# A change to a kernel

A Trainium2 kernel in raw Bass. Each change is traced through the code before it is run; then its result is given, and at the end why.

## The inputs

From the reference program:

~~~python
D_MODEL = 1024
BATCH = 1
SEQ = 512
DEPTH = 1
GRID_W = 64
CTX_LEN = 256
DA_HEADS = 4
DA_HEAD_DIM = 64
DA_V_DIM = 2 * DA_HEAD_DIM
DA_WIDTH = DA_HEADS * DA_V_DIM
HG_HEADS = 4
HG_HEAD_DIM = 128
HG_WIDTH = HG_HEADS * HG_HEAD_DIM
MIX_WIDTH = DA_WIDTH + HG_WIDTH
IN_WIDTH = 3 * DA_WIDTH + 5 * HG_WIDTH
SPLITS = (DA_WIDTH, 2 * DA_WIDTH, 3 * DA_WIDTH, 3 * DA_WIDTH + HG_WIDTH,
          3 * DA_WIDTH + 2 * HG_WIDTH, 3 * DA_WIDTH + 3 * HG_WIDTH, 3 * DA_WIDTH + 4 * HG_WIDTH)
CTX_KV_END = 3 * DA_WIDTH + 3 * HG_WIDTH
CTX_SPLITS = (DA_WIDTH, 2 * DA_WIDTH, 2 * DA_WIDTH + HG_WIDTH, 2 * DA_WIDTH + 2 * HG_WIDTH)
CHUNK = 64
Q_BLOCK = 128
N_EXPERTS = 16
CAPACITY_FACTOR = 2
EXPERT_FF = 1024
ROPE_THETA = 10000.0
NORM_EPS = 1e-6
N_MIXERS = 3
N_LAYERS_A = len(range(0, DEPTH, N_MIXERS))
N_LAYERS_B = len(range(1, DEPTH, N_MIXERS))
N_LAYERS_C = len(range(2, DEPTH, N_MIXERS))
RMS_EPS = 1e-6
D_FF = 4 * D_MODEL
CONV_W = 4
GDN_DK = 128
GDN_DV = 128
def setup_inputs(seed=0):
    out = dict(first_inputs(seed))
    for name, value in second_inputs(seed + 1).items():
        if name != "x":
            out[name + "_2"] = value
    return out
def setup_inputs(seed=0):
    import zlib
    import numpy as np
    out = dict(_drawn_inputs(seed))
    spreads = {}
    factors = {'norm_post_ffn': 3.047,
     'norm_mix_g_2': 3.326,
     'norm_mlp_g_2': 11.962,
     'gdn_o_norm_g_2': 18.12,
     'final_norm_g_2': 7.689}
    for name, (base, spread) in spreads.items():
        noise = np.random.default_rng([zlib.crc32(name.encode()), seed]).standard_normal(out[name].shape)
        drawn = base * np.exp(spread * noise) if base else spread * noise
        out[name] = jnp.asarray(drawn.astype(out[name].dtype))
    for name, factor in factors.items():
        out[name] = (out[name] * factor).astype(out[name].dtype)
    return out
~~~

## The kernel

This version passes the check below. Parts that the changes do not touch are left out, as marked.

~~~python
import math
import numpy as np
import concourse.bass as bass
import concourse.mybir as mybir
F32 = mybir.dt.float32
F32R = mybir.dt.float32r
U8 = mybir.dt.uint8
ALU = mybir.AluOpType
ACT = mybir.ActivationFunctionType
AX = mybir.AxisListType
P = 128
D = 1024
KD = D // P
T = 512
TC = 256
TT = T // P
# ... lines 17 to 19 left out
COLS = 512
# ... lines 21 to 25 left out
EXPERTS = 16
# ... lines 27 to 31 left out
LEVELS = [1, 2, 4, 8, 16, 32, 64]
KB = 1024
# ... lines 34 to 37 left out
S_ADA, S_IN, S_REST, S_OUT, S_EXP, S_GIN, S_GOUT, S_MLP, S_END = 0, 4, 12, 20, 22, 118, 126, 128, 144
RING = 4
def shape_constants():
    i = np.arange(P)
    ident = np.eye(P, dtype=np.float32)
# ... lines 43 to 49 left out
    after = (i[:, None] > i[None, :]).astype(np.float32)
# ... lines 51 to 58 left out
    table = np.concatenate([ident, rot, upto, after, np.cos(ang), np.sin(ang), slot, slot_col], axis=1)
# ... lines 60 to 65 left out
    half = P // 2
# ... lines 67 to 75 left out
def allocate(nc):
# ... lines 77 to 81 left out
    m.table = place("table", [P, TABLE], 64 * KB)
    m.ident = m.table[:, 0:P]
    m.rot = m.table[:, P:2 * P]
    m.upto = m.table[:, 2 * P:3 * P]
    m.after = m.table[:, 3 * P:4 * P]
# ... lines 87 to 107 left out
    m.gate2 = place("gate2", [P, D], at + 4 * KB)
    at += 8 * KB
    m.eps = place("eps", [P, 1], at)
# ... lines 111 to 114 left out
    def arena(name, shape, kb, dtype=F32):
        size = int(np.prod(shape[1:])) * (1 if dtype == U8 else 4)
        assert kb * KB + size <= 122 * KB + 0, name
        return place(name, shape, work + int(kb * KB), dtype)
    def scratch(name, shape, kb, dtype=F32):
        return place(name, shape, kb * KB, dtype)
    def small(name, shape, at, dtype=F32):
        return place(name, shape, gates + at, dtype)
    m.arena, m.scratch, m.small = arena, scratch, small
    m.bank = nc.alloc_psum_tensor("bank", [P, 8, COLS], F32)
# ... lines 125 to 160 left out
def stream(eng, m, I, first, last, freed=None):
# ... lines 162 to 165 left out
def slab_wait(eng, m, s):
    eng.wait_ge(m.slab_loaded[slot_of(s)], 16 * loads_of(s))
def slab_part(m, s, i, by_rows):
    w = m.ring[:, slot_of(s)]
    return w[:, 2 * i:2 * i + 2, :] if by_rows else w[:, :, i * P:(i + 1) * P]
# ... lines 171 to 173 left out
def shaped(part, by_rows):
    return part[:, :].rearrange("p (k n) -> p k n", n=COLS if by_rows else P)
def product3(pe, out, a, b, start, stop):
    for i, (x, y) in enumerate(((a[0], b[0]), (a[0], b[1]), (a[1], b[0]))):
        mm = pe.matmul(out, x, y, start=(start and i == 0), stop=(stop and i == 2))
# ... lines 179 to 186 left out
def modulation(nc, m, I):
# ... lines 188 to 194 left out
    xn = m.xn1
# ... lines 196 to 199 left out
    bank = m.bank
# ... lines 201 to 216 left out
    with nc.Block() as block:
# ... lines 218 to 234 left out
        def _(pool):
            pool.memset(sc[:, :, :], 0.0).then_inc(silu_zero, 1)
            pool.memset(m.eps[:, :], EPS).then_inc(consts_set, 1)
            pool.memset(m.ones[:, :], 1.0).then_inc(consts_set, 1)
            pool.wait_ge(masks_in, 16)
            pool.tensor_copy(m.masks[:, :, :].rearrange("p n q -> p (n q)"), wide_masks[:, 0:full])
            pool.tensor_copy(m.near_masks[:, :, :].rearrange("p n q -> p (n q)"), wide_masks[:, full:])
# ... lines 242 to 270 left out
        def _(dve):
# ... lines 272 to 287 left out
            cols = bank[:, 2, :].rearrange("p (j g r) -> p g j r", j=4, r=32)[:, :, :, 0:2]
# ... lines 289 to 293 left out
def hidden_transposed(nc, m, I):
    bank, hT, xn = m.bank, m.hT, m.xn1
    turned = m.sem("h_turned")
# ... lines 297 to 311 left out
        def _(dve):
            for k in range(KD):
                dve.wait_ge(turned, k + 1)
                dve.tensor_scalar(hT[:, k, TC:TA], bank[:, 2 * (k % 4), :], m.a1[:, k, 0:1], m.mod[:, k, 0:1],
                                  ALU.mult, ALU.add).then_inc(lat_out, 1)
        @block.scalar
        def _(act):
            for k in range(KD):
                act.wait_ge(turned, k + 1)
                act.activation(hT[:, k, 0:TC], bank[:, 2 * (k % 4) + 1, 0:TC], ACT.Identity,
                               scale=m.a1[:, k, 1:2], bias=m.mod[:, k, 1:2]).then_inc(ctx_out, 1)
def project_in(nc, m, I):
    bank = m.bank
# ... lines 325 to 327 left out
    NB = len(bufs)
# ... lines 329 to 354 left out
    w_hi, w_lo = m.sem("in_w_hi_ready"), m.sem("in_w_lo_ready")
# ... lines 356 to 360 left out
    sig_out, dve_gate = m.sem("hg_sig_out"), m.sem("hg_gate_out")
    gates = [u for u in range(len(units)) if kinds[u] == "gate"]
    tmp = m.arena("rot_sin", [P, 2, T], 88)
    turned, by_cos, by_sin = m.sem("rot_turned"), m.sem("rot_by_cos"), m.sem("rot_by_sin")
# ... lines 365 to 389 left out
    with nc.Block() as block:
        @block.sync
        def _(sp):
            for n, name in enumerate(("q1", "k1", "q2", "k2")):
                sp.dma_start(lv[:, n, :], I["da_lambda_" + name].partition_broadcast(P)).then_inc(lam_in, 16)
            stream(sp, m, I, S_IN + 2, S_IN + 8, lambda s: (w_lo, 4 * (s - S_IN + 1)))
        @block.tensor
        def _(pe):
# ... lines 398 to 403 left out
            for q, (s, i, by_rows, made) in enumerate(quarters):
                pe.wait_ge(w_lo, q + 1)
                hi, lo = [shaped(b, by_rows) for b in bufs[q % NB]]
# ... lines 407 to 430 left out
        def _(pool):
            for r, u in enumerate(turns):
                pool.wait_ge(turned, r + 1)
                pool.tensor_tensor(turn_of(u), turn_of(u), m.cos, ALU.mult).then_inc(by_cos, 1)
        @block.scalar
        def _(act):
            def leading(q):
                s, i, by_rows, _ = quarters[q]
                slab_wait(act, m, s)
                if q >= NB:
                    act.wait_ge(*used(q - NB))
                act.activation(shaped(bufs[q % NB][0], by_rows), slab_part(m, s, i, by_rows), ACT.Copy).then_inc(w_hi, 1)
# ... lines 443 to 467 left out
        def _(dve):
            def rest(q):
                s, i, by_rows, _ = quarters[q]
                dve.wait_ge(w_hi, q + 1)
                hi, lo = [shaped(b, by_rows) for b in bufs[q % NB]]
                dve.tensor_tensor(lo, slab_part(m, s, i, by_rows), hi, ALU.subtract).then_inc(w_lo, 1)
# ... lines 474 to 523 left out
def attention(nc, m, I):
    bank, q, k, v, out = m.bank, m.proj["qT"], m.proj["kT"], m.proj["v"], m.mix_da
    SCALE = HD ** -0.5
    units = [(h, t) for h in range(HEADS) for t in range(TT)]
    N = len(units)
# ... lines 529 to 532 left out
    st = m.arena("softmax_stats", [P, 5, N, 2], 119)
# ... lines 534 to 541 left out
    turned = m.sem("diff_turned")
# ... lines 543 to 550 left out
    with nc.Block() as block:
        @block.sync
        def _(sp):
            stream(sp, m, I, S_REST, S_REST + 2)
        @block.tensor
        def _(pe):
            def turn(w):
# ... lines 558 to 648 left out
    bank, q, hv = m.bank, m.proj["hqT"], m.proj["hv"]
# ... lines 650 to 708 left out
        def _(pool):
            pool.memset(bias[:, :, :], 0.0).then_inc(bias_set, 1)
            pool.memset(norm[:, :, :], 1.0).then_inc(bias_set, 1)
# ... lines 712 to 862 left out
def mix_outputs(nc, m, I):
    bank, hv, hg, da = m.bank, m.proj["hv"], m.proj["hg"], m.mix_da
# ... lines 865 to 873 left out
    o_ready, squared, summed, rooted, inverse, scaled = [
# ... lines 875 to 882 left out
    with nc.Block() as block:
        @block.sync
        def _(sp):
            sp.dma_start(w[:, 0:1], I["da_subln"].rearrange("o p -> p o")).then_inc(weights_in, 16)
            sp.dma_start(w[:, 1:2], I["hg_norm"].rearrange("o p -> p o")).then_inc(weights_in, 16)
            sp.dma_start(m.vecs[:, V_PREFFN:V_PREFFN + KD].rearrange("p (r j) -> p r j", r=2),
                         I["norm_pre_ffn"][0, :].rearrange("(r p j) -> p r j", r=2, j=4)).then_inc(quarter_in, 16)
            sp.wait_ge(weights_in, 32)
# ... lines 891 to 927 left out
        def _(dve):
# ... lines 929 to 951 left out
            for b in range(2):
                g = 2 - 2 * b
                cols = bank[:, TT + b, :].rearrange("p (j g r) -> p g j r", j=4, r=32)[:, g:g + 2, :, 0]
# ... lines 955 to 959 left out
def turn_features(nc, m, tag, sources, dst, scale=None, shift=None, loads=None):
    bank = m.bank
    turned = m.sem(f"{tag}_turned")
# ... lines 963 to 966 left out
            def _(sp):
                loads(sp)
        @block.tensor
        def _(pe):
            for k, tiles in enumerate(sources):
                for t, src in enumerate(tiles):
                    mm = pe.transpose(bank[:, k, t * P:(t + 1) * P], src, m.ident)
                mm.then_inc(turned, 1)
# ... lines 975 to 1000 left out
def norm_steps(m, tag, x, xn, st, gate=None, gated=None, weight=None, quarters=False):
    bank = m.bank
    n = Shared()
    n.ready, n.squared, n.rooted, n.inverse, n.gated, n.added = [
        m.sem(f"{tag}_{s}") for s in ("ready", "squared", "rooted", "inverse", "gated", "added")]
    n.summed = m.sem(f"{tag}_summed")
    n.squared2, n.rooted2, n.inverse2, n.scaled, n.scaled_act, n.turned = [
        m.sem(f"{tag}_{s}") for s in ("squared2", "rooted2", "inverse2", "scaled", "scaled_act", "turned")]
    def total(t):
        return bank[:, 2 * t:2 * t + 2, :].rearrange("p a n -> p (a n)")
    def part(t, i):
        cols = slice(i * COLS, (i + 1) * COLS)
# ... lines 1013 to 1016 left out
    def cols(i):
        return slice(i * COLS, (i + 1) * COLS)
    def act_first(act, t):
        for i in range(2):
            act.wait_ge(n.ready, 2 * t + i + 1)
            act.activation(xn[:, t, cols(i)], bank[:, 2 * t + i, :], ACT.Square, accum_out=st[:, i, t:t + 1]).then_inc(n.squared, 1)
        act.wait_ge(n.summed, t + 1)
        act.activation(st[:, 3, t:t + 1], st[:, 2, t:t + 1], ACT.Sqrt, bias=m.eps[:, :], scale=1.0 / D).then_inc(n.rooted, 1)
    def act_second(act, t):
        act.wait_ge(n.added, t + 1)
        act.activation(xn[:, t, :], x[:, t, :], ACT.Square, accum_out=st[:, 5, t:t + 1]).then_inc(n.squared2, 1)
        act.wait_ge(n.squared2, t + 1)
        act.activation(st[:, 6, t:t + 1], st[:, 5, t:t + 1], ACT.Sqrt, bias=m.eps[:, :], scale=1.0 / D).then_inc(n.rooted2, 1)
        if weight is None:
            src, dst = part(t, 1)
            act.wait_ge(n.inverse2, t + 1)
            act.activation(dst, src, ACT.Copy, scale=st[:, 7, t:t + 1]).then_inc(n.scaled_act, 1)
    def dve_gate(dve, t):
        for i in range(2):
            dve.wait_ge(n.squared, 2 * t + i + 1)
            if i:
                dve.tensor_tensor(st[:, 2, t:t + 1], st[:, 0, t:t + 1], st[:, 1, t:t + 1], ALU.add).then_inc(n.summed, 1)
            dve.tensor_tensor(gated(t)[:, cols(i)], bank[:, 2 * t + i, :], gate[:, cols(i)], ALU.mult).then_inc(n.gated, 1)
    def dve_add(dve, t):
# ... lines 1041 to 1050 left out
    def dve_second(dve, t):
# ... lines 1052 to 1060 left out
    def turn(pe, t):
        pe.wait_ge(n.scaled, t + 1)
        if weight is None:
            pe.wait_ge(n.scaled_act, t + 1)
        for k in range(KD):
            mm = pe.transpose(bank[:, 2 * t + k // 4, (k % 4) * P:(k % 4 + 1) * P], xn[:, t, k * P:(k + 1) * P], m.ident)
            if k % 4 == 3:
                mm.then_inc(n.turned, 1)
    n.act_first, n.act_second, n.dve_gate, n.dve_add, n.dve_second, n.turn = act_first, act_second, dve_gate, dve_add, dve_second, turn
    return n
def split_steps(m, tag, turned, parts):
    bank = m.bank
    n = Shared()
    n.hi_out, n.lo_out = m.sem(f"{tag}_hi_out"), m.sem(f"{tag}_lo_out")
# ... lines 1075 to 1078 left out
    def act_hi(act, t):
        for i in range(2):
            act.wait_ge(turned, 2 * t + i + 1)
            act.activation(place(parts[0], t, i), source(t, i), ACT.Copy).then_inc(n.hi_out, 1)
    def dve_lo(dve, t):
        for i in range(2):
            dve.wait_ge(n.hi_out, 2 * t + i + 1)
            dve.tensor_tensor(place(parts[1], t, i), source(t, i), place(parts[0], t, i), ALU.subtract).then_inc(n.lo_out, 1)
    n.act_hi, n.dve_lo = act_hi, dve_lo
    return n
AHEAD = 4
def ahead_product(pe, m, u, w, h, cols):
    for k in range(KD):
        mm = product3(pe, m.bank[:, u, cols], (w[0][:, k, :], w[1][:, k, :]), (h[0][:, k, cols], h[1][:, k, cols]),
                      k == 0, k == KD - 1)
    return mm
def project_out(nc, m, I):
    bank = m.bank
# ... lines 1097 to 1104 left out
    st = m.arena("out1_stats", [P, 8, TT], 102)
    n = norm_steps(m, "out1", m.x, m.xn2, st, m.gate1, lambda t: gated[:, t % 2, :], quarters=True)
    h_act, h_dve = m.sem("h2_by_act"), m.sem("h2_by_dve")
    with nc.Block() as block:
# ... lines 1109 to 1123 left out
        def _(pool):
            pool.memset(m.w_router[:, :, :], 0.0).then_inc(zeroed, 1)
        @block.tensor
        def _(pe):
# ... lines 1128 to 1142 left out
            for t in range(TT):
                for half in range(2):
                    slab_wait(pe, m, S_OUT + half)
# ... lines 1146 to 1148 left out
                    mm.then_inc(n.ready, 1)
# ... lines 1150 to 1160 left out
        def _(act):
            def take(t):
                act.wait_ge(n.turned, 2 * t + 1)
# ... lines 1164 to 1167 left out
            def take_parts(t):
                act.wait_ge(parts_ready, t + 1)
                act.activation(partial[:, t % 2, :], bank[:, 1, t * P:(t + 1) * P], ACT.Copy).then_inc(parts_out, 1)
# ... lines 1171 to 1180 left out
        def _(dve):
            def take(t):
                dve.wait_ge(n.turned, 2 * t + 2)
# ... lines 1184 to 1187 left out
            dve.tensor_reduce(fold[:, :], m.ident.rearrange("p (g n) -> p n g", g=4)[:, 0:EXPERTS, :], AX.X, ALU.add).then_inc(fold_ready, 1)
            dve.wait_ge(x_in, 16)
            for t in range(TT):
                if t:
                    take(t - 1)
                n.dve_gate(dve, t)
                n.dve_add(dve, t)
                n.dve_second(dve, t)
            take(TT - 1)
def route(nc, m, I):
    bank = m.bank
    E = EXPERTS
# ... lines 1200 to 1202 left out
    st = m.arena("router_stats", [P, 3, TT], 82.5)
# ... lines 1204 to 1215 left out
    m.mix_norm_in = m.sem("mix_norm_in")
    with nc.Block() as block:
        @block.sync
        def _(sp):
            stream(sp, m, I, S_EXP + 4, S_EXP + 5)
            sp.wait_ge(m.x_kept, 16 * TT)
            stream(sp, m, I, S_EXP + 3, S_EXP + 4)
            stream(sp, m, I, S_EXP + 8, S_EXP + 9)
            sp.dma_start(m.table[:, 4 * P:4 * P + 2 * T], I["norm_mix_g_2"][0:1, :].partition_broadcast(P)).then_inc(m.mix_norm_in, 16)
        @block.tensor
        def _(pe):
            pe.wait_ge(aff_ready, 1)
            for t in range(TT):
                mm = pe.transpose(bank[0:E, 1, t * P:(t + 1) * P], aff[:, t, :], m.ident)
            mm.then_inc(aff_turned, 1)
            pe.wait_ge(place_ready, 1)
            for t in range(TT):
                mm = pe.transpose(bank[:, 2, t * E:(t + 1) * E], place[:, t * P:(t + 1) * P], m.ident[0:E, 0:E])
            mm.then_inc(place_turned, 1)
        @block.scalar
        def _(act):
            act.wait_ge(logit_less, 1)
            act.activation(ex[:, :, :], lg[:, :, :], ACT.Exp).then_inc(expd, 1)
        @block.vector
        def _(dve):
# ... lines 1241 to 1243 left out
            link(dve.tensor_reduce(st[:, 0, :], raw, AX.X, ALU.max))
            dve.tensor_tensor(lg[:, :, :], raw, st[:, 0, :].unsqueeze(2).to_broadcast([P, TT, E]), ALU.subtract).then_inc(logit_less, 1)
            dve.wait_ge(expd, 1)
            link(dve.tensor_reduce(st[:, 1, :], ex[:, :, :], AX.X, ALU.add))
            link(dve.reciprocal(st[:, 2, :], st[:, 1, :]))
            dve.tensor_tensor(aff[:, :, :], ex[:, :, :], st[:, 2, :].unsqueeze(2).to_broadcast([P, TT, E]), ALU.mult).then_inc(aff_ready, 1)
# ... lines 1250 to 1253 left out
                link(dve.match_replace(left[:, :], top[:, :], left[:, :], -1.0))
            link(dve.tensor_scalar(chosen[:, :], left[:, :], 0.0, None, ALU.is_lt))
            link(dve.tensor_tensor_scan(place[:, :], ones[:, :], chosen[:, :], 0.0, ALU.mult, ALU.add))
# ... lines 1257 to 1262 stand in the diff
    PAIRS = EXPERTS // 2
    xin = m.arena("xinT", [P, KD, P], 94)
    sig = m.arena("gate_sig", [P, COLS], 98)
# ... lines 1266 to 1283 left out
    y_hi = m.sem("expert_out_hi_ready")
    y_lo = m.sem("expert_out_lo_ready")
    spread_out = m.sem("pair_spread_out")
# ... lines 1287 to 1294 stand in the diff
    with nc.Block() as block:
        @block.sync
        def _(sp):
            stream(sp, m, I, S_EXP + SLOTS + 1, S_GIN + 2, used)
# ... lines 1299 to 1304 stand in the diff
                pe.wait_ge(onehot_ready, i + 1)
                if i >= 2:
                    pe.wait_ge(summed, NS * (i - 1))
# ... lines 1308 to 1312 left out
                for t in range(TT):
                    pe.transpose(bank[:, 2, t * P:(t + 1) * P], m.onehot[:, t, :], m.ident)
# ... lines 1315 to 1318 left out
            def up_product(e, name, b, part_ready, ready):
                for r in range(2):
                    s = at[name, e, r]
                    slab_wait(pe, m, s)
# ... lines 1323 to 1327 left out
                    mm.then_inc(ready if r else part_ready, 1)
            def turn_hidden(e):
                pe.wait_ge(hid_ready, e + 1)
                for c in range(4):
                    mm = pe.transpose(bank[:, 6, c * P:(c + 1) * P], hid[:, c * P:(c + 1) * P], m.ident)
                mm.then_inc(hid_turned, 1)
            def down_product(e):
                pe.wait_ge(hidT_ready, e + 1)
                if e:
                    pe.wait_ge(y_lo, 2 * e)
                for r in range(2):
                    s = at["d", e, r]
                    slab_wait(pe, m, s)
# ... lines 1341 to 1346 left out
            def spread_pair(i):
                pe.wait_ge(spread_ready, i + 1)
                pe.wait_ge(y_lo, 4 * (i + 1))
                for q in range(NS):
                    t, n = divmod(q, 2)
                    if q >= 2:
                        pe.wait_ge(summed, NS * i + q - 1)
                    for part in range(2):
                        mm = pe.matmul(bank[:, q % 2, :], m.spread[:, i % 2, t * P:(t + 1) * P],
                                       m.y[part][:, n * COLS:(n + 1) * COLS], start=(part == 0), stop=(part == 1))
                    mm.then_inc(spread_out, 1)
            gather(0)
            for e in range(EXPERTS + 1):
                if e < EXPERTS:
# ... lines 1361 to 1366 left out
                        pe.wait_ge(hid_ready, e - 1)
                    up_product(e, "g", 2 + 2 * (e % 2), g_half, g_ready)
                    if e % 2 and e >= 3:
# ... lines 1370 to 1381 stand in the diff
                act.wait_ge(gathered, i + 1)
                for k in range(4):
                    ins = act.activation(xin[:, k, :], bank[:, 0, k * P:(k + 1) * P], ACT.Identity,
# ... lines 1385 to 1387 left out
                if i >= 2:
                    act.wait_ge(spread_out, NS * (i - 1))
                act.activation(m.spread[:, i % 2, :], bank[:, 2, :], ACT.Copy).then_inc(spread_ready, 1)
                for r in range(2):
                    for half in range(2):
                        act.activation(m.slot_aff[half * H:(half + 1) * H, 2 * i + r:2 * i + r + 1],
                                       bank[r * H:(r + 1) * H, 3, r:r + 1], ACT.Copy).then_inc(slot_aff_ready, 1)
            take_in(0)
            for e in range(EXPERTS + 1):
                if e < EXPERTS:
                    act.wait_ge(g_ready, e + 1)
                    if e:
                        act.wait_ge(hid_ready, e)
                    act.activation(sig[:, :], bank[:, 2 + 2 * (e % 2), :], ACT.Sigmoid).then_inc(sig_ready, 1)
# ... lines 1402 to 1407 stand in the diff
                    i, r = divmod(e - 1, 2)
                    act.wait_ge(y_ready, e)
                    if i and r == 0:
                        act.wait_ge(spread_out, NS * i)
# ... lines 1412 to 1417 stand in the diff
                if i:
                    dve.wait_ge(onehot_used, i)
                dve.tensor_tensor(m.onehot[:, :, :].rearrange("p t (e c) -> p t e c", c=H),
# ... lines 1421 to 1423 left out
            def take_in(i):
# ... lines 1425 to 1429 left out
                if i + 1 < PAIRS:
                    mark(i + 1)
            def add_pair(i):
                for q in range(NS):
                    t, n = divmod(q, 2)
                    dst = m.moe[:, t, n * COLS:(n + 1) * COLS]
                    dve.wait_ge(spread_out, NS * i + q + 1)
                    if i:
                        dve.wait_ge(summed, NS * (i - 1) + q + 1)
                        dve.tensor_tensor(dst, dst, bank[:, q % 2, :], ALU.add).then_inc(summed, 1)
                    else:
                        dve.tensor_copy(dst, bank[:, q % 2, :]).then_inc(summed, 1)
            mark(0)
            take_in(0)
# ... lines 1444 to 1453 stand in the diff
                    dve.scalar_tensor_tensor(out=hid[:, :].rearrange("p (j q) -> p q j", j=4),
                                             in0=bank[:, b + 1, :].rearrange("p (q j) -> p q j", j=4), scalar=m.slot_aff[:, e:e + 1],
                                             in1=sig[:, :].rearrange("p (q j) -> p q j", j=4),
# ... lines 1457 to 1563 stand in the diff
    h = m.h3_parts
    bufs = split_buffers(m, "gdn_w", (32, 40))
    NB = len(bufs)
    late = slice(T // 2, T)
# ... lines 1568 to 1573 left out
    partial = m.small("rate_parts", [P, T], 4 * KB)
    NQ = QKV + 8
    w_in = m.sem("w_rates_in")
    w_hi, w_lo = m.sem("gdn_w_hi_ready"), m.sem("gdn_w_lo_ready")
# ... lines 1578 to 1586 left out
    with nc.Block() as block:
        @block.sync
        def _(sp):
            sp.dma_start(rb[:, 0, :], I["gdn_a_log_2"].partition_broadcast(P)).then_inc(rb_in, 16)
            sp.dma_start(rb[:, 1, :], I["gdn_dt_bias_2"].partition_broadcast(P)).then_inc(rb_in, 16)
            sp.wait_ge(zeroed, 1)
            sp.dma_start(wab[:, :, 0:2 * GH], I["gdn_w_in_2"][0, :, 8 * COLS:8 * COLS + 2 * GH].rearrange("(k p) n -> p k n", p=P)).then_inc(w_in, 16)
            stream(sp, m, I, S_GIN + RING, S_GIN + RING + 1)
            stream(sp, m, I, S_GIN + RING + 1, S_GIN + 8, lambda s: (w_lo, 4 * (s - S_GIN + 1) - AHEAD))
            stream(sp, m, I, S_GOUT, S_GOUT + 2, lambda s: (w_lo, 4 * (s - S_GIN + 1) - AHEAD))
        @block.tensor
        def _(pe):
            def both(k, cols):
                return h[0][:, k, cols], h[1][:, k, cols]
            for q in range(AHEAD):
                ahead_product(pe, m, q, [shaped(b, False) for b in m.gdn_ahead[q]], h, late).then_inc(used, 1)
# ... lines 1603 to 1609 left out
            for q in range(AHEAD, QKV):
                hi, lo = [shaped(b, False) for b in bufs[q % NB]]
                pe.wait_ge(w_lo, q + 1 - AHEAD)
# ... lines 1613 to 1616 left out
                for k in range(KD):
                    mm = product3(pe, bank[:, q % 8, :], (hi[:, k, :], lo[:, k, :]), both(k, slice(0, T)), k == 0, k == KD - 1)
# ... lines 1619 to 1626 left out
            for q in range(QKV, NQ):
                n, i = divmod(q - QKV, 4)
                hi, lo = [shaped(b, True) for b in bufs[q % NB]]
                pe.wait_ge(w_lo, q + 1 - AHEAD)
# ... lines 1631 to 1641 left out
        def _(dve):
            def rest(q):
                by_rows = q >= QKV
                dve.wait_ge(w_hi, q + 1 - AHEAD)
                hi, lo = [shaped(b, by_rows) for b in bufs[q % NB]]
                dve.tensor_tensor(lo, slab_part(m, S_GIN + q // 4, q % 4, by_rows), hi, ALU.subtract).then_inc(w_lo, 1)
            dve.tensor_reduce(fold[:, :], m.ident.rearrange("p (g n) -> p n g", g=4)[:, 0:2 * GH, :], AX.X, ALU.add).then_inc(fold_ready, 1)
# ... lines 1649 to 1683 left out
        def _(act):
            def leading(q):
                slab_wait(act, m, S_GIN + q // 4)
                if q >= AHEAD + NB:
                    act.wait_ge(used, q - NB + 1)
                act.activation(shaped(bufs[q % NB][0], q >= QKV), slab_part(m, S_GIN + q // 4, q % 4, q >= QKV),
                               ACT.Copy).then_inc(w_hi, 1)
            act.wait_ge(m.spilled, 16 * TT)
# ... lines 1692 to 1725 left out
        def _(pool):
            pool.memset(wab[:, :, :], 0.0).then_inc(zeroed, 1)
            for u in range(QKV):
                pool.wait_ge(sig_ready, u + 1)
                pool.tensor_tensor(m.qkvT[:, u, :], acc[:, u % 2, :], sig[:, u % 2, :], ALU.mult).then_inc(stored, 1)
def gdn_pairs(nc, m, I):
    bank = m.bank
# ... lines 1733 to 1754 left out
    turned = m.sem("gdn_turned")
    squared, k_out, v_out, summed, rooted = [m.sem(f"gdn_{n}") for n in ("squared", "k_out", "v_out", "sums", "rooted")]
# ... lines 1757 to 1765 left out
    done = m.sem("pair_done")
# ... lines 1767 to 1776 left out
    with nc.Block() as block:
# ... lines 1778 to 1802 left out
        def _(pe):
            def turn(n):
# ... lines 1805 to 1932 left out
def gdn_inverse(nc, m, I):
    bank = m.bank
# ... lines 1935 to 1941 left out
    ident, upper = m.inv_ident, m.inv_upper
# ... lines 1943 to 1945 left out
    last = len(LEVELS) - 1
    rounds = [(l, c) for l in range(last + 1) for c in range(TT)]
    N = len(rounds)
# ... lines 1949 to 1959 left out
    with nc.Block() as block:
        @block.sync
        def _(sp):
            sp.dma_start(w[:, :], I["gdn_o_norm_g_2"].partition_broadcast(P)).then_inc(w_in, 16)
# ... lines 1964 to 1978 left out
        def _(pe):
# ... lines 1980 to 1987 left out
            def first(r):
# ... lines 1989 to 1992 left out
                for g in range(G):
                    for d in range(2) if l < last else (1,):
                        for s in range(2):
                            cols = half(d) if l < last else half(0)
# ... lines 1997 to 2010 left out
            def turn(r):
                l, c = rounds[r]
                pe.wait_ge(merged, r + 1)
                if r >= 2:
                    pe.wait_ge(lower_out, r - 1)
                for g in range(G):
                    mm = pe.transpose(bank[:, 6 + r % 2, g * P:(g + 1) * P], upper[:, c, g].rearrange("p s n -> p (s n)"), m.ident)
                mm.then_inc(lower_ready, 1)
# ... lines 2019 to 2082 left out
def gdn_scan(nc, m, I):
    bank = m.bank
    NB = TT * 2
# ... lines 2086 to 2092 left out
    unused = m.arena("gate_root_of_eps", [P, 1], 121.25)
# ... lines 2094 to 2204 left out
def gate_steps(m):
# ... lines 2206 to 2211 left out
    n.squared, n.added, n.summed, n.rooted, n.inverse, n.scaled, n.done = [
        m.sem(f"gdn_gate_{s}") for s in ("squared", "added", "summed", "rooted", "inverse", "scaled", "done")]
# ... lines 2214 to 2236 left out
    def dve_gate(dve, t):
        dve.wait_ge(n.scaled, t + 1)
        dve.tensor_tensor(o[:, t, :], o[:, t, :], gate[:, t, :], ALU.mult).then_inc(n.done, 1)
    n.act_square, n.dve_sum, n.act_root, n.dve_inverse, n.act_scale, n.dve_gate = (
        act_square, dve_sum, act_root, dve_inverse, act_scale, dve_gate)
    return n
def gdn_project_out(nc, m, I):
    bank = m.bank
    x_in = m.sem("x3_again")
    weight = m.arena("mlp_norm_rows", [P, D], 112)
    st = m.arena("out3_stats", [P, 8, TT], 121.5)
# ... lines 2248 to 2251 left out
    weight_in = m.sem("mlp_norm_in")
    w_hi, w_lo = m.sem("mlp_ahead_hi"), m.sem("mlp_ahead_lo")
    early = slice(0, T // 2)
    gate = m.gate_steps
    o_turned, o_act, o_dve = m.sem("og_turned"), m.sem("og_by_act"), m.sem("og_by_dve")
    with nc.Block() as block:
        @block.sync
        def _(sp):
            sp.dma_start(m.x[:, :, :], m.x_spill).then_inc(x_in, 16)
            sp.dma_start(weight[:, :], I["norm_mlp_g_2"][0:1, :].partition_broadcast(P)).then_inc(weight_in, 16)
            stream(sp, m, I, S_MLP, S_MLP + 2)
            stream(sp, m, I, S_MLP + 2, S_MLP + RING, lambda s: (n.ready, 2 * TT))
            sp.wait_ge(weight_in, 16)
        @block.tensor
        def _(pe):
            def start(u):
                pe.wait_ge(w_lo, u + 1)
                pe.wait_ge(h.lo_out, TT)
                ahead_product(pe, m, u, [shaped(b, False) for b in m.mlp_bufs[u]], m.h4_parts, early)
# ... lines 2271 to 2319 left out
        def _(dve):
# ... lines 2321 to 2332 left out
            for t in range(TT):
                if t:
                    h.dve_lo(dve, t - 1)
                if t == 1:
                    take(3)
                    for q in range(AHEAD):
                        hi, lo = [shaped(b, False) for b in m.mlp_bufs[q]]
# ... lines 2340 to 2344 left out
def mlp(nc, m, I, out):
    bank, x = m.bank, m.x
# ... lines 2347 to 2350 left out
    NB = len(bufs)
# ... lines 2352 to 2355 left out
    st = m.small("final_stats", [P, 3, TT], 4 * KB)
    quarters = [(S_MLP + 4 * g + j, i, g, j - 2 if j >= 2 else None) for g in range(GROUPS) for j in range(4) for i in range(4)]
    NQ = len(quarters)
    w_hi, w_lo = m.sem("mlp_w_hi_ready"), m.sem("mlp_w_lo_ready")
# ... lines 2360 to 2362 left out
    added = m.sem("mlp_added")
    w_in, sums, roots, inverse = m.sem("final_w_in"), m.sem("final_sums"), m.sem("final_roots"), m.sem("final_inverse")
    done, stored = m.sem("final_done"), m.sem("y_stored")
    y = out[0].rearrange("(t p) d -> p t d", p=P)
    def ups(q):
        return sum(n is None for _, _, _, n in quarters[:q])
    with nc.Block() as block:
        @block.sync
        def _(sp):
            sp.dma_start(w[:, :], I["final_norm_g_2"].rearrange("(o d) -> o d", o=1).partition_broadcast(P)).then_inc(w_in, 16)
            stream(sp, m, I, S_MLP + RING, S_MLP + RING + 1)
            stream(sp, m, I, S_MLP + RING + 1, S_END, lambda s: (w_lo, 4 * (s - S_MLP + 1) - AHEAD))
            for t in range(TT):
                sp.wait_ge(done, t + 1)
                sp.dma_start(y[:, t, :], x[:, t, :]).then_inc(stored, 16)
            sp.wait_ge(stored, 16 * TT)
        @block.tensor
        def _(pe):
            for u in range(AHEAD):
                ahead_product(pe, m, u, [shaped(b, False) for b in bufs[u]], h_parts, slice(T // 2, T)).then_inc(used, 1)
            for q, (s, i, g, n) in list(enumerate(quarters))[AHEAD:]:
                pe.wait_ge(w_lo, q + 1 - AHEAD)
                hi, lo = [shaped(b, n is not None) for b in bufs[q % NB]]
# ... lines 2386 to 2403 left out
        def _(act):
            def leading(q):
                s, i, _, n = quarters[q]
                slab_wait(act, m, s)
                act.wait_ge(used, q - NB + 1)
                act.activation(shaped(bufs[q % NB][0], n is not None), slab_part(m, s, i, n is not None), ACT.Copy).then_inc(w_hi, 1)
            for q, (s, i, g, n) in enumerate(quarters):
# ... lines 2411 to 2418 left out
                if n is None:
                    act.wait_ge(squared, u + 1)
                    act.activation(up[0][:, u % KD, :], sq[:, u % 2, :], ACT.Copy).then_inc(up_hi, 1)
            for t in range(TT):
                act.wait_ge(added, (2 * GROUPS - 1) * TT + t + 1)
                if t == 0:
                    act.wait_ge(up_lo, GROUPS * KD)
                if t >= 2:
                    act.wait_ge(sums, t - 1)
                act.activation(junk[:, t % 2, :], x[:, t, :], ACT.Square, accum_out=st[:, 0, t:t + 1]).then_inc(sums, 1)
                act.wait_ge(sums, t + 1)
                act.activation(st[:, 1, t:t + 1], st[:, 0, t:t + 1], ACT.Sqrt, bias=m.eps[:, :], scale=1.0 / D).then_inc(roots, 1)
        @block.gpsimd
        def _(pool):
            for u in range(GROUPS * KD):
                pool.wait_ge(relu, u + 1)
                if u >= 2:
                    pool.wait_ge(up_lo, u - 1)
                pool.tensor_tensor(sq[:, u % 2, :], r[:, u % 2, :], r[:, u % 2, :], ALU.mult).then_inc(squared, 1)
        @block.vector
        def _(dve):
            def rest(q):
                s, i, _, n = quarters[q]
                dve.wait_ge(w_hi, q + 1 - AHEAD)
                hi, lo = [shaped(b, n is not None) for b in bufs[q % NB]]
                dve.tensor_tensor(lo, slab_part(m, s, i, n is not None), hi, ALU.subtract).then_inc(w_lo, 1)
            for q, (s, i, g, n) in enumerate(quarters):
                if n is None:
                    u = ups(q)
                    dve.wait_ge(up_hi, u + 1)
                    dve.tensor_tensor(up[1][:, u % KD, :], sq[:, u % 2, :], up[0][:, u % KD, :], ALU.subtract).then_inc(up_lo, 1)
                elif i == 3:
                    dve.wait_ge(used, q + 1)
                    for t in range(TT):
                        o = x[:, t, n * COLS:(n + 1) * COLS]
                        dve.tensor_tensor(o, o, bank[:, 4 + t, :], ALU.add).then_inc(added, 1)
# ... lines 2455 to 2457 left out
            for t in range(TT):
                dve.wait_ge(roots, t + 1)
                dve.reciprocal(st[:, 2, t:t + 1], st[:, 1, t:t + 1]).then_inc(inverse, 1)
                dve.wait_ge(inverse, t + 1)
                dve.scalar_tensor_tensor(out=x[:, t, :], in0=x[:, t, :], scalar=st[:, 2, t:t + 1], in1=w[:, :],
                                         op0=ALU.mult, op1=ALU.mult).then_inc(done, 1)
# ... lines 2464 to 2473 left out
        mm = pe.matmul(m.bank[q:q + 32, b + g // 4, :], m.silu_c[:, k, :], w[:, g * COLS:(g + 1) * COLS],
                       start=(k == first), stop=(k == last), skip_group_check=True)
    return mm
def slab_tile(m, s):
    if s < S_IN:
        return ada_slab(m, s)
    if S_EXP <= s < S_GIN:
# ... lines 2481 to 2483 left out
def build(nc, I, out, stop=None, dump=None):
# ... lines 2485 to 2507 left out
    m.moe = m.arena("expert_sum", [P, TT, D], 64)
    m.y = (m.arena("expert_out_hi", [P, D], 80, F32R), m.arena("expert_out_lo", [P, D], 84, F32R))
    m.onehot = m.arena("onehot", [P, TT, P], 88)
    m.spread = m.arena("spread", [P, 2, T], 90, F32R)
    m.aff = m.arena("affinity", [P, TT, EXPERTS], 104)
    m.posT = m.arena("placeT", [P, TT, EXPERTS], 104.25)
    m.slot_aff = m.arena("slot_affinity", [P, EXPERTS], 104.5)
    m.xn3 = m.arena("xn3", [P, TT, D], 48)
    NB = 2 * TT
    m.x_spill = nc.dram_tensor("x3_spill", (P, TT, D), F32).ap()
# ... lines 2518 to 2525 left out
    m.rates = m.small("rates", [P, TT, 2 * GH], 0)
    m.beta = m.small("beta", [P, TT, GH], 256)
    m.neg_beta = m.small("neg_beta", [P, TT, GH], 384)
    m.neg_beta_decay = m.small("neg_beta_decay", [P, TT, GH], 512)
    m.g = m.small("g_log", [P, TT, GH], 640)
    m.decays = m.small("decays", [P, 3, TT, GH], 768)
    m.q_eps = m.small("q_eps", [P, TT, GH], 1152)
# ... lines 2533 to 2535 left out
    def sem(name):
        held.append(nc.alloc_semaphore(name))
        return held[-1]
    m.sem = sem
# ... lines 2540 to 2545 left out
        if stop == stage.__name__:
            dump(nc, m)
            return
# ... lines 2549 to 2555 stand in the diff
        "w_in", "da_lambda_q1", "da_lambda_k1", "da_lambda_q2", "da_lambda_k2", "da_subln", "hg_lower_bound",
        "hg_norm", "w_out", "w_router", "w_gate", "w_up", "w_down", "norm_mix_g_2", "norm_mlp_g_2", "mlp_w1_2",
        "mlp_w2_2", "gdn_w_in_2", "gdn_conv_w_2", "gdn_a_log_2", "gdn_dt_bias_2", "gdn_o_norm_g_2", "gdn_w_out_2",
# ... lines 2559 to 2565 left out
    I = {name: nc.dram_tensor(name, a.shape, mybir.dt.from_np(a.dtype), kind="ExternalInput").ap()
         for name, a in arrays.items()}
# ... lines 2568 to 2571 left out
~~~

## The check

Each version is built for the chip and then run in the instruction-level simulator with its race detector on. The run must end, and the outputs must be finite and agree with the reference within bounds. A version can fail by a data race, a semaphore race, a deadlock, NaN or inf, wrong values, a read of memory that it has not written, or a refusal by the build. The simulator fills memory that was never written with NaN and refuses most reads of bytes that still belong to an earlier tile. The race detector takes semaphore waits and drains, with what follows from them, as order. Queue order serves between TensorE's matmuls and transposes, except in the row-tile case below; on another engine it does not order a compute instruction's write after an earlier compute instruction's read, whatever the distance. It also counts as data races, when nothing orders them, two engines on one PSUM bank and 32-partition quadrant, reads included; two matmuls from different row tiles of one tiling mode into one bank and quadrant; and two Pool instructions in which different Q7 cores both read or both write the same 16 partitions, the cores being counted from each operand's start partition. A wait on an engine's compute instruction covers its earlier compute instructions. Most reads of SBUF or PSUM bytes last written under another tensor's name are refused, padding included.

## Change 1, to the kernel above

~~~diff
--- before.py
+++ after.py
@@ -1257,6 +1257,108 @@
             dve.tensor_tensor(place[:, :], place[:, :], chosen[:, :], ALU.mult).then_inc(place_ready, 1)
             dve.wait_ge(place_turned, 1)
             dve.tensor_copy(m.posT[:, :, :], bank[:, 2, 0:TT * E].rearrange("p (t e) -> p t e", e=E))
+def output_norms(m, done):
+    bank, x, xn = m.bank, m.x, m.xn3
+    last = EXPERTS // 2 - 1
+    st = m.arena("out2_stats", [P, 8, TT], 110)
+    unused = m.small("root_of_eps", [P, 1], 4 * KB)
+    weight = m.table[:, 4 * P:4 * P + 2 * T]
+    m.h3_parts = (m.arena("h3T_hi", [P, KD, T], 16, F32R), m.arena("h3T_lo", [P, KD, T], 0, F32R))
+    m.gdn_ahead = [(m.arena("gdn_w_hi_a", [P, KD * P], 94, F32R), m.arena("gdn_w_lo_a", [P, KD * P], 98, F32R)),
+                   (m.arena("gdn_w_hi_b", [P, KD * P], 102, F32R), m.arena("gdn_w_lo_b", [P, KD * P], 106, F32R)),
+                   (m.arena("gdn_w_hi_c", [P, KD * P], 80, F32R), m.arena("gdn_w_lo_c", [P, KD * P], 84, F32R)),
+                   (m.arena("gdn_w_hi_d", [P, KD * P], 90, F32R), m.small("gdn_w_lo_d", [P, KD * P], 0, F32R))]
+    n = norm_steps(m, "out2", x, xn, st, m.gate2, lambda t: m.moe[:, t, :], weight)
+    h = split_steps(m, "h3", n.turned, m.h3_parts)
+    weight_in = m.mix_norm_in
+    m.x_back = m.sem("x2_back")
+    w_hi, w_lo = m.sem("gdn_ahead_hi"), m.sem("gdn_ahead_lo")
+    m.spilled = m.sem("x3_spilled")
+    early = slice(0, T // 2)
+    def sums(pe, t):
+        for half in range(2):
+            pe.matmul(bank[:, 2 * t + half, :], m.ident, m.moe[:, t, half * COLS:(half + 1) * COLS], start=True, stop=False)
+    def leading(act, q):
+        act.activation(shaped(m.gdn_ahead[q][0], False), slab_part(m, S_GIN, q, False), ACT.Copy).then_inc(w_hi, 1)
+    def rest(dve, q):
+        hi, lo = [shaped(b, False) for b in m.gdn_ahead[q]]
+        dve.wait_ge(w_hi, q + 1)
+        dve.tensor_tensor(lo, slab_part(m, S_GIN, q, False), hi, ALU.subtract).then_inc(w_lo, 1)
+    def first_act(act):
+        act.activation(unused[:, :], m.eps[:, :], ACT.Sqrt)
+        slab_wait(act, m, S_GIN)
+        leading(act, 0)
+    def first_dve(dve):
+        rest(dve, 0)
+    def sync(sp):
+        for t in range(TT):
+            sp.wait_ge(n.added, t + 1)
+            sp.dma_start(m.x_spill[:, t, :], x[:, t, :]).then_inc(m.spilled, 16)
+    def tensor(pe):
+        for t in range(TT):
+            if t >= TT // 2:
+                pe.wait_ge(done[1], 2 * EXPERTS)
+                sums(pe, t)
+            for half in range(2):
+                cols = slice(half * COLS, (half + 1) * COLS)
+                for part in range(2):
+                    pe.wait_ge(done[part], 2 * EXPERTS)
+                    mm = pe.matmul(bank[:, 2 * t + half, :], m.spread[:, last % 2, t * P:(t + 1) * P],
+                                   m.y[part][:, cols], start=False, stop=(part == 1))
+                mm.then_inc(n.ready, 1)
+        def start(q):
+            pe.wait_ge(w_lo, q + 1)
+            pe.wait_ge(h.lo_out, TT)
+            ahead_product(pe, m, q, [shaped(b, False) for b in m.gdn_ahead[q]], m.h3_parts, early)
+        n.turn(pe, 0)
+        n.turn(pe, 1)
+        start(0)
+        n.turn(pe, 2)
+        start(1)
+        start(2)
+        n.turn(pe, 3)
+        start(3)
+    def scalar(act):
+        leading(act, 1)
+        n.act_first(act, 0)
+        n.act_first(act, 1)
+        n.act_second(act, 0)
+        n.act_first(act, 2)
+        n.act_second(act, 1)
+        h.act_hi(act, 0)
+        h.act_hi(act, 1)
+        leading(act, 2)
+        n.act_first(act, 3)
+        n.act_second(act, 2)
+        leading(act, 3)
+        h.act_hi(act, 2)
+        n.act_second(act, 3)
+        h.act_hi(act, 3)
+    def vector(dve):
+        rest(dve, 1)
+        n.dve_gate(dve, 0)
+        dve.wait_ge(m.x_back, 16)
+        n.dve_add(dve, 0)
+        n.dve_gate(dve, 1)
+        dve.wait_ge(weight_in, 16)
+        n.dve_second(dve, 0)
+        n.dve_add(dve, 1)
+        n.dve_gate(dve, 2)
+        n.dve_second(dve, 1)
+        n.dve_add(dve, 2)
+        h.dve_lo(dve, 0)
+        h.dve_lo(dve, 1)
+        n.dve_gate(dve, 3)
+        n.dve_second(dve, 2)
+        n.dve_add(dve, 3)
+        rest(dve, 2)
+        h.dve_lo(dve, 2)
+        n.dve_second(dve, 3)
+        rest(dve, 3)
+        h.dve_lo(dve, 3)
+    n.sums, n.first_act, n.first_dve = sums, first_act, first_dve
+    n.sync, n.tensor, n.scalar, n.vector = sync, tensor, scalar, vector
+    return n
 def experts(nc, m, I):
     bank = m.bank
     H = CAP
@@ -1287,8 +1389,8 @@
     summed = m.sem("expert_sum_added")
     at = {slab: S_EXP + n for n, slab in enumerate(EXPERT_SLABS)}
     NS = 2 * TT
+    tail = output_norms(m, (y_hi, y_lo))
     X_AFTER = max(s for s in range(S_EXP, S_GIN) if slot_of(s) == 7)
-    m.x_back = m.sem("x2_back")
     def used(s):
         name, e, r = EXPERT_SLABS[s - S_EXP]
         return {"g": (g_half, g_ready), "u": (u_half, u_ready), "d": (y_half, y_ready)}[name][r], e + 1
@@ -1299,6 +1401,7 @@
             sp.wait_ge(*used(X_AFTER))
             sp.dma_start(m.x[:, :, :], m.x_spill[:, :, :]).then_inc(m.x_back, 16)
             stream(sp, m, I, S_GIN + 2, S_GIN + RING, used)
+            tail.sync(sp)
         @block.tensor
         def _(pe):
             def gather(i):
@@ -1370,12 +1473,17 @@
                         spread_pair((e - 3) // 2)
                 if e:
                     turn_hidden(e - 1)
+                if e == EXPERTS:
+                    pe.wait_ge(summed, NS * (PAIRS - 1))
+                    tail.sums(pe, 0)
                 if e < EXPERTS:
                     up_product(e, "u", 3 + 2 * (e % 2), u_half, u_ready)
                 if e % 2 and e < EXPERTS - 1:
                     gather(e // 2 + 1)
                 if e:
                     down_product(e - 1)
+            tail.sums(pe, 1)
+            tail.tensor(pe)
         @block.scalar
         def _(act):
             def take_in(i):
@@ -1402,6 +1510,8 @@
                 if e:
                     act.wait_ge(hid_turned, e)
                     act.activation(hidT[:, :, :], bank[:, 6, :].rearrange("p (c n) -> p c n", c=4), ACT.Copy).then_inc(hidT_ready, 1)
+                if e == EXPERTS:
+                    tail.first_act(act)
                 if e % 2 and e < EXPERTS - 1:
                     take_in(e // 2 + 1)
                 if e:
@@ -1412,6 +1522,7 @@
                     for half in range(2):
                         act.activation(m.y[0][r * H:(r + 1) * H, half * COLS:(half + 1) * COLS], bank[half * H:(half + 1) * H, 7, :],
                                        ACT.Copy).then_inc(y_hi, 1)
+            tail.scalar(act)
         @block.vector
         def _(dve):
             def mark(i):
@@ -1444,10 +1555,10 @@
             for e in range(EXPERTS + 1):
                 if e < EXPERTS:
                     b = 2 + 2 * (e % 2)
+                    if e % 2 and e >= 3:
+                        add_pair((e - 3) // 2)
                     dve.wait_ge(sig_ready, e + 1)
                     dve.tensor_tensor(sig[:, :], sig[:, :], bank[:, b, :], ALU.mult).then_inc(silu_ready, 1)
-                    if e % 2 and e >= 3:
-                        add_pair((e - 3) // 2)
                     dve.wait_ge(silu_ready, e + 1)
                     dve.wait_ge(u_ready, e + 1)
                     dve.wait_ge(slot_aff_ready, 4 * (e // 2 + 1))
@@ -1457,107 +1568,15 @@
                                              op0=ALU.mult, op1=ALU.mult).then_inc(hid_ready, 1)
                 if e % 2 and e < EXPERTS - 1:
                     take_in(e // 2 + 1)
+                if e == EXPERTS:
+                    tail.first_dve(dve)
                 if e:
                     i, r = divmod(e - 1, 2)
                     for half in range(2):
                         dst = slice(r * H, (r + 1) * H), slice(half * COLS, (half + 1) * COLS)
                         dve.wait_ge(y_hi, 2 * (e - 1) + half + 1)
                         dve.tensor_tensor(m.y[1][dst], bank[half * H:(half + 1) * H, 7, :], m.y[0][dst], ALU.subtract).then_inc(y_lo, 1)
-def scatter(nc, m, I):
-    bank, x, xn = m.bank, m.x, m.xn3
-    last = EXPERTS // 2 - 1
-    st = m.arena("out2_stats", [P, 8, TT], 110)
-    unused = m.arena("root_of_eps", [P, 1], 111)
-    weight = m.table[:, 4 * P:4 * P + 2 * T]
-    m.h3_parts = (m.arena("h3T_hi", [P, KD, T], 16, F32R), m.arena("h3T_lo", [P, KD, T], 0, F32R))
-    m.gdn_ahead = [(m.arena("gdn_w_hi_a", [P, KD * P], 94, F32R), m.arena("gdn_w_lo_a", [P, KD * P], 98, F32R)),
-                   (m.arena("gdn_w_hi_b", [P, KD * P], 102, F32R), m.arena("gdn_w_lo_b", [P, KD * P], 106, F32R)),
-                   (m.arena("gdn_w_hi_c", [P, KD * P], 80, F32R), m.arena("gdn_w_lo_c", [P, KD * P], 84, F32R)),
-                   (m.arena("gdn_w_hi_d", [P, KD * P], 90, F32R), m.small("gdn_w_lo_d", [P, KD * P], 0, F32R))]
-    n = norm_steps(m, "out2", x, xn, st, m.gate2, lambda t: m.moe[:, t, :], weight)
-    h = split_steps(m, "h3", n.turned, m.h3_parts)
-    weight_in = m.mix_norm_in
-    w_hi, w_lo = m.sem("gdn_ahead_hi"), m.sem("gdn_ahead_lo")
-    m.spilled = m.sem("x3_spilled")
-    early = slice(0, T // 2)
-    with nc.Block() as block:
-        @block.sync
-        def _(sp):
-            for t in range(TT):
-                sp.wait_ge(n.added, t + 1)
-                sp.dma_start(m.x_spill[:, t, :], x[:, t, :]).then_inc(m.spilled, 16)
-        @block.tensor
-        def _(pe):
-            for t in range(TT):
-                for half in range(2):
-                    cols = slice(half * COLS, (half + 1) * COLS)
-                    pe.matmul(bank[:, 2 * t + half, :], m.ident, m.moe[:, t, cols], start=True, stop=False)
-                    for part in range(2):
-                        mm = pe.matmul(bank[:, 2 * t + half, :], m.spread[:, last % 2, t * P:(t + 1) * P],
-                                       m.y[part][:, cols], start=False, stop=(part == 1))
-                    mm.then_inc(n.ready, 1)
-            def start(q):
-                pe.wait_ge(w_lo, q + 1)
-                pe.wait_ge(h.lo_out, TT)
-                ahead_product(pe, m, q, [shaped(b, False) for b in m.gdn_ahead[q]], m.h3_parts, early)
-            n.turn(pe, 0)
-            n.turn(pe, 1)
-            start(0)
-            n.turn(pe, 2)
-            start(1)
-            start(2)
-            n.turn(pe, 3)
-            start(3)
-        @block.scalar
-        def _(act):
-            def leading(q):
-                act.activation(shaped(m.gdn_ahead[q][0], False), slab_part(m, S_GIN, q, False), ACT.Copy).then_inc(w_hi, 1)
-            slab_wait(act, m, S_GIN)
-            leading(0)
-            leading(1)
-            act.activation(unused[:, :], m.eps[:, :], ACT.Sqrt)
-            n.act_first(act, 0)
-            n.act_first(act, 1)
-            n.act_second(act, 0)
-            n.act_first(act, 2)
-            n.act_second(act, 1)
-            h.act_hi(act, 0)
-            h.act_hi(act, 1)
-            leading(2)
-            n.act_first(act, 3)
-            n.act_second(act, 2)
-            leading(3)
-            h.act_hi(act, 2)
-            n.act_second(act, 3)
-            h.act_hi(act, 3)
-        @block.vector
-        def _(dve):
-            def rest(q):
-                hi, lo = [shaped(b, False) for b in m.gdn_ahead[q]]
-                dve.wait_ge(w_hi, q + 1)
-                dve.tensor_tensor(lo, slab_part(m, S_GIN, q, False), hi, ALU.subtract).then_inc(w_lo, 1)
-            rest(0)
-            rest(1)
-            n.dve_gate(dve, 0)
-            dve.wait_ge(m.x_back, 16)
-            n.dve_add(dve, 0)
-            n.dve_gate(dve, 1)
-            dve.wait_ge(weight_in, 16)
-            n.dve_second(dve, 0)
-            n.dve_add(dve, 1)
-            n.dve_gate(dve, 2)
-            n.dve_second(dve, 1)
-            n.dve_add(dve, 2)
-            h.dve_lo(dve, 0)
-            h.dve_lo(dve, 1)
-            n.dve_gate(dve, 3)
-            n.dve_second(dve, 2)
-            n.dve_add(dve, 3)
-            rest(2)
-            h.dve_lo(dve, 2)
-            n.dve_second(dve, 3)
-            rest(3)
-            h.dve_lo(dve, 3)
+            tail.vector(dve)
 def gdn_project(nc, m, I):
     bank = m.bank
     QKV = 3 * GH
@@ -2549,7 +2568,7 @@
     mlp(nc, m, I, out)
 STAGES = [modulation, hidden_transposed, project_in, attention,
           recurrence, mix_outputs, turn_mix, project_out, route,
-          experts, scatter, gdn_project, gdn_pairs, gdn_inverse, gdn_scan,
+          experts, gdn_project, gdn_pairs, gdn_inverse, gdn_scan,
           gdn_project_out]
 RELEASE = (mix_outputs, gdn_project, gdn_inverse)
 USED = ["x", "c", "ctx", "c_ctx", "w_ada", "b_ada", "norm_pre_mix", "norm_post_mix", "norm_pre_ffn", "norm_post_ffn",
~~~

### Trace

1. The diff in order.
 - `scatter` becomes `output_norms(m, done)`, which returns pieces for each engine. `root_of_eps` moves from arena 111 to `m.small(..., 4 * KB)`. Weight buffers, `h3_parts`, `out2_stats` and `m.x_back` are created there.
 - The identity products split off as `sums`. The first weight quarter is handled by `first_act` and `first_dve`.
 - `experts` creates `tail`; SP appends `tail.sync`.
 - PE at e = 16 waits on `summed` and runs `sums(0)` into banks 0 and 1. `sums(1)` follows the loop into banks 2 and 3, then `tail.tensor`.
 - ACT and DVE call `first_act` and `first_dve` at e = 16, then `tail.scalar` and `tail.vector`.
 - DVE's `add_pair` moves before the `silu_ready` multiply.
 - `STAGES` drops `scatter`, so the Block boundary goes too.

2. Do banks 0 and 1 still have readers at `sums(pe, 0)`? `add_pair` runs for e = 3, 5, ..., 15, pairs 0 to 6, eight increments each, so `summed` reaches 56. PE waits for `NS * (PAIRS - 1)` = 8 * 7 = 56. That covers both DVE's PSUM reads and its writes of `m.moe`. The last `gather` is number 7 at e = 13; ACT's bank 0 reads precede its `slot_aff_ready` increments to 32, which DVE needs before `hid_ready` 15. These banks are free.

3. Banks 2 and 3 at `sums(pe, 1)`: expert 14 was the last to use them. The sigmoid, the silu multiply and the final multiply all precede `hid_ready` 15, which `turn_hidden(14)` waits for. Expert 15 uses banks 4 and 5, read before `hid_ready` 16. Closed by `pe.wait_ge(hid_ready, e + 1)`.

4. Banks 4 to 7 in the tail: t = 2 and t = 3 start after `done[1]` >= 32. DVE's `y_lo` counts 2 per expert, 32 in all, and each follows its read of bank 7. ACT's `hidT` copy from bank 6 and its bank 7 copies precede `y_hi` 32, waited for at t = 0. The Trainium skill's PSUM page says `first_mm` clears bits over one bank and the quadrants written. Each open sum has its own bank, so `down_product` in bank 7 does not clear the bits of banks 0 and 1.

5. Last pair's operands: `m.spread[:, 1]` for pair 7 is written by ACT at e = 13, before `y_hi` 32. `m.y[0]` and `m.y[1]` are covered by the two `done` waits. Their reads come after the writes, under the same names.

6. Is early weight work ordered? `leading(act, 0)` writes arena 94 to 98, formerly `xin`. ACT has waited for `hid_turned` 16, and PE's `up_product(15)` comes earlier in TensorE order. `rest(dve, 0)` writes 98 to 102, over `sig` at 98 to 100. DVE read `sig` itself, but the path `hid_ready` 16, PE, `hid_turned` 16, ACT, `w_hi` 1, DVE orders the write after that read. `leading(act, 1)` over 102 to 106, including `slot_aff` at 104.5, follows ACT's `y_ready` 16 wait; DVE's last `slot_aff` read precedes `hid_ready` 16.

7. Can the early waits form a cycle? At e = 16 ACT waits for slab S_GIN, having already incremented `hidT_ready` to 16. PE's `down_product(15)` needs `y_lo` 30, given by DVE in the e = 15 trip, before `first_dve`. SP therefore gets its slab releases. DVE's `w_hi` wait needs only ACT's copy. No cycle is visible.

8. Does moving `add_pair` block DVE? At e = 3 it waits for `spread_out` 1. PE's `spread_pair(0)` needs `spread_ready` 1 and `y_lo` 4; DVE gave the latter at e = 2. It does not need silu of e = 3. A middle trip, e = 9, needs `y_lo` 16, given at e = 8; e = 15 needs 28, given at e = 14. The order stays feasible.

9. `m.x`: the DMA back follows `used(X_AFTER)`, and `dve.wait_ge(m.x_back, 16)` precedes the first `dve_add`. `tail.sync` spills only after `n.added`, so its write to `x_spill` follows the load from it. `xn3` at 48 to 64 and `h3_parts` at 0 to 32 are written after `n.ready` or `n.turned`, hence after all expert PE reads.

10. The moved name: `unused = m.small("root_of_eps", [P, 1], 4 * KB)`. `small` places at `gates + at`, thus at `gates + 4096`, 4 bytes per partition. Who owns that byte range? The allocator has `m.gate2 = place("gate2", [P, D], at + 4 * KB)` followed by `at += 8 * KB`: two 4 KiB rows, of which `gate2` is the second. The line that sets `gates` is left out.

11. Does the printed use fix `gates`? `gdn_w_lo_d` is `m.small(..., 0)` with 8 * 128 * 4 = 4096 bytes, filled while `gate2` is still read, so it covers exactly the first row. `rate_parts` and `final_stats` take offset 4 KiB only in `gdn_project` and `mlp`, after the last gate use. `rates`, `beta` and the others stay in the first 4 KiB. The fit is `gates` = the start of the first gate row, so `root_of_eps` is `gate2[:, 0]`.

12. Follow it. At e = 16 ACT runs `act.activation(unused[:, :], m.eps[:, :], ACT.Sqrt)`. `gate2` was filled earlier; no printed line refills it. Then DVE's `dve_gate(0)`, i = 0, waits for `squared` 1 and reads `gate[:, cols(i)]`, columns 0 to 511 of `gate2`. Column 0 was last written under the name `root_of_eps`. ACT's write precedes its `squared` increment, so this is ordered and no race. The value would be sqrt(1e-6) = 1e-3 in place of the gate, but the read under another name is refused first. Previously arena 111 missed `gate2`, which sits outside the arena.

13. Weighing: banks, semaphore counts and early weight buffers hold. The one fault is the dummy square root landing on live `gate2`, met on every schedule if `gates` is the base inferred in step 11. The expected failure is a refused read of `gate2` at the first `dve_gate` of the tail; the hidden base line leaves some doubt.

Verdict before the run: it reads memory that it has not written, or goes out of bounds (chance of passing: 17 in 100).

### Result

The version read memory that it had not written, or went out of bounds.

~~~text
RuntimeError: Attempt to read data for sbuf tensor gate2_60 (id: 17) accessed memory that's potentially conflicting with
  - root_of_eps_4689 (line 79, 
~~~

## Trying a fix

Steps 10 to 12 found this: the refused tensor `gate2_60` is the second gate row, and `root_of_eps_4689` is the `small` tensor at 4 KB. The message is cut after "line 79". A repair needs four dead bytes at e = 16; arena 98, the spent `sig`, has printed order on both sides.

~~~diff
--- before.py
+++ after.py
@@ -1262,5 +1262,5 @@
     last = EXPERTS // 2 - 1
     st = m.arena("out2_stats", [P, 8, TT], 110)
-    unused = m.small("root_of_eps", [P, 1], 4 * KB)
+    unused = m.arena("root_of_eps", [P, 1], 98)
     weight = m.table[:, 4 * P:4 * P + 2 * T]
     m.h3_parts = (m.arena("h3T_hi", [P, KD, T], 16, F32R), m.arena("h3T_lo", [P, KD, T], 0, F32R))
~~~

`gate2` keeps its bytes. The last reads of `sig` reach ACT through `hid_ready` 16 and `hid_turned` 16. DVE overwrites arena 98 to 102 as `gdn_w_lo_a` only after `w_hi` 1, raised by a later ACT instruction, so the dummy root is ordered before it and never read. No count or space total changes. The remaining risk is a second fault in the tail that the refused read hid, perhaps in a left-out tenant or wait. Chance of passing: 85 in 100.

The patched version passed the check.

The run confirms that the refused read is gone and that no second fault shows in the simulator; the patched version was not run on a chip. The patch cures the fault: `gate2` keeps its bytes, and the early square root stays. It adds no wait and gives up nothing of the change. Any other offset inside `sig`, such as arena 99, has the same order on both sides. The message names `gate2` as the tensor met; which of its columns was met rests on the left-out base of `gates`.

## Why change 1 failed

The deciding rule is the check's own: most reads of SBUF or PSUM bytes last written under another tensor's name are refused, and the read of `gate2` is one of them. Before the change, `root_of_eps` had arena offset 111, away from `gate2`, so the gate's bytes kept their name up to the last `dve_gate`.

A chip would be harmed: by the code, one gate value per partition would hold about the square root of `EPS` (0.001 if `EPS`, which is not printed, is 1e-6), and `dve_gate` multiplies by it. Not run on a chip.

The trace in hindsight. The deciding steps are 10 to 12. One reason in step 11 is false: `gdn_w_lo_d` is not filled while `gate2` is still read. `rest(dve, 3)` writes it, and in `vector` that call comes after `n.dve_gate(dve, 3)`, the last printed read of the gate row, so it does not fix the `gates` base. The overlap inferred there is right all the same: the message settles it, though not that the column is 0. The counts hold on recount: `summed` 7 * 8 = 56, `y_lo` 30 before `down_product(15)` and 32 at the end, `gdn_w_lo_d` 4096 bytes. The 1e-3 of step 12 took `EPS` from the input constants, since the kernel's own value is not printed. The bank and semaphore claims of steps 2 to 8 are supported by the patched version, which keeps those lines and passes the check.

To carry over. When a throwaway output is moved to a new hand-chosen address so that it can run earlier, resolve the address to its owner. Check that the earlier reads there are ordered before the new write, and that no tensor there is read afterwards without being written again first. If a later write reuses the bytes, check the order of the two writes as well.
